# Last quarter's shared partial sums of the MLP down projection: scaling moved to the Scalar engine, the add into the residual stream moved to accumulating GpSimd DMAs, and the transpose pipeline of the stream rescheduled around them

A Trainium2 kernel in raw Bass, reviewed for correctness before it was run.

## The reference

~~~python
import math
import jax, jax.numpy as jnp
from jax import lax
import numpy as np
D_MODEL = 2048
BATCH = 1
SEQ = 256
DEPTH = 2
N_A = DEPTH // 2
N_B = DEPTH - N_A
DA_HEADS = 8
DA_HEAD_DIM = 128
DA_ROT = DA_HEAD_DIM // 4
DA_QKV = 3 * DA_HEADS * 2 * DA_HEAD_DIM
MLA_HEADS = 16
Q_LORA = 384
KV_LORA = 512
QK_NOPE = 128
QK_ROPE = 64
V_DIM = 128
D_FF = 4 * D_MODEL
ROPE_THETA = 500000.0
Q_BLOCK = 128
NORM_EPS = 1e-6
SUBLN_EPS = 1e-5
kernel_name = "yoco_diffattn_mla_hybrid"
def rms_norm(x, g, eps=NORM_EPS):
    xf = x.astype(jnp.float32)
    y = xf * lax.rsqrt(jnp.mean(xf * xf, axis=-1, keepdims=True) + eps)
    return (y * g.astype(jnp.float32)).astype(x.dtype)
def rope_cos_sin(positions, rot_dim, dtype):
    inv = ROPE_THETA ** (-jnp.arange(0, rot_dim, 2, dtype=jnp.float32) / rot_dim)
    ang = positions.astype(jnp.float32)[..., None] * inv
    return jnp.cos(ang).astype(dtype), jnp.sin(ang).astype(dtype)
def apply_rope(x, cos, sin):
    x1, x2 = jnp.split(x, 2, axis=-1)
    return jnp.concatenate([x1 * cos - x2 * sin, x2 * cos + x1 * sin], axis=-1)
def partial_rope(x, cos, sin, rot):
    return jnp.concatenate([apply_rope(x[..., :rot], cos, sin), x[..., rot:]], axis=-1)
def to_blocks(t):
    B, S = t.shape[:2]
    return jnp.moveaxis(t.reshape((B, S // Q_BLOCK, Q_BLOCK) + t.shape[2:]), 1, 0)
def from_blocks(t):
    t = jnp.moveaxis(t, 0, 1)
    return t.reshape((t.shape[0], t.shape[1] * t.shape[2]) + t.shape[3:])
def causal_softmax(s, blk_idx, seq):
    q_pos = blk_idx * Q_BLOCK + jnp.arange(Q_BLOCK)
    mask = jnp.arange(seq)[None, :] <= q_pos[:, None]
    return jax.nn.softmax(jnp.where(mask, s, -jnp.inf), axis=-1)
def diff_attention_core(q1, q2, k1, k2, v, lam):
    S = q1.shape[1]
    scale = DA_HEAD_DIM ** -0.5
    def block(args):
        qa, qb, i = args
        s1 = jnp.einsum('bqhd,bkhd->bhqk', qa, k1, preferred_element_type=jnp.float32) * scale
        s2 = jnp.einsum('bqhd,bkhd->bhqk', qb, k2, preferred_element_type=jnp.float32) * scale
        a = causal_softmax(s1, i, S) - lam * causal_softmax(s2, i, S)
        return jnp.einsum('bhqk,bkhe->bqhe', a.astype(v.dtype), v)
    out = lax.map(block, (to_blocks(q1), to_blocks(q2), jnp.arange(S // Q_BLOCK)))
    return from_blocks(out)
def diff_attention(h, w_qkv, lam_vecs, subln_g, w_o, cos, sin, layer_idx):
    B, S, _ = h.shape
    n_qk = DA_HEADS * 2 * DA_HEAD_DIM
    q, k, v = jnp.split(h @ w_qkv, [n_qk, 2 * n_qk], axis=-1)
    c, s_ = cos[:, :, None, :], sin[:, :, None, :]
    q = partial_rope(q.reshape(B, S, 2 * DA_HEADS, DA_HEAD_DIM), c, s_, DA_ROT)
    k = partial_rope(k.reshape(B, S, 2 * DA_HEADS, DA_HEAD_DIM), c, s_, DA_ROT)
    q = q.reshape(B, S, DA_HEADS, 2, DA_HEAD_DIM)
    k = k.reshape(B, S, DA_HEADS, 2, DA_HEAD_DIM)
    v = v.reshape(B, S, DA_HEADS, 2 * DA_HEAD_DIM)
    lam_init = 0.8 - 0.6 * math.exp(-0.3 * layer_idx)
    lv = lam_vecs.astype(jnp.float32)
    lam = jnp.exp(jnp.sum(lv[0] * lv[1])) - jnp.exp(jnp.sum(lv[2] * lv[3])) + lam_init
    o = diff_attention_core(q[..., 0, :], q[..., 1, :], k[..., 0, :], k[..., 1, :], v, lam)
    o = rms_norm(o, subln_g, eps=SUBLN_EPS) * (1.0 - lam_init)
    return o.reshape(B, S, DA_HEADS * 2 * DA_HEAD_DIM) @ w_o
def shared_latent_kv(x, kv_in_norm_g, w_dkv, kv_norm_g, w_ukv, cos, sin):
    B, S, _ = x.shape
    kv_a = rms_norm(x, kv_in_norm_g) @ w_dkv
    c_kv = rms_norm(kv_a[..., :KV_LORA], kv_norm_g)
    k_rope = apply_rope(kv_a[..., KV_LORA:], cos, sin)
    kv = (c_kv @ w_ukv).reshape(B, S, MLA_HEADS, QK_NOPE + V_DIM)
    return kv[..., :QK_NOPE], k_rope, kv[..., QK_NOPE:]
def mla_core(q_nope, q_rope, k_nope, k_rope, v):
    S = q_nope.shape[1]
    scale = (QK_NOPE + QK_ROPE) ** -0.5
    def block(args):
        qn, qr, i = args
        s = (jnp.einsum('bqhd,bkhd->bhqk', qn, k_nope, preferred_element_type=jnp.float32)
             + jnp.einsum('bqhr,bkr->bhqk', qr, k_rope, preferred_element_type=jnp.float32)) * scale
        p = causal_softmax(s, i, S)
        return jnp.einsum('bhqk,bkhd->bqhd', p.astype(v.dtype), v)
    out = lax.map(block, (to_blocks(q_nope), to_blocks(q_rope), jnp.arange(S // Q_BLOCK)))
    return from_blocks(out)
def mla_attention(h, w_dq, q_norm_g, w_uq, w_o, k_nope, k_rope, v, cos, sin):
    B, S, _ = h.shape
    cq = rms_norm(h @ w_dq, q_norm_g)
    q = (cq @ w_uq).reshape(B, S, MLA_HEADS, QK_NOPE + QK_ROPE)
    q_rope = apply_rope(q[..., QK_NOPE:], cos[:, :, None, :], sin[:, :, None, :])
    o = mla_core(q[..., :QK_NOPE], q_rope, k_nope, k_rope, v)
    return o.reshape(B, S, MLA_HEADS * V_DIM) @ w_o
def sq_relu_mlp(h, w_up, w_down):
    return jnp.square(jax.nn.relu(h @ w_up)) @ w_down
def setup_inputs(seed: int = 0) -> dict:
    key = jax.random.key(seed)
    ks = jax.random.split(key, 24)
    f32 = jnp.float32
    def w(k, shape, fan_in):
        return jax.random.normal(k, shape, f32) * (fan_in ** -0.5)
    def gain(k, shape):
        return 1.0 + 0.02 * jax.random.normal(k, shape, f32)
    return {
        "x": jax.random.normal(ks[0], (BATCH, SEQ, D_MODEL), f32),
        "positions": jnp.broadcast_to(jnp.arange(SEQ, dtype=jnp.int32), (BATCH, SEQ)),
        "a_norm_g": gain(ks[1], (N_A, D_MODEL)),
        "a_w_qkv": w(ks[2], (N_A, D_MODEL, DA_QKV), D_MODEL),
        "a_lambda": 0.1 * jax.random.normal(ks[3], (N_A, 4, DA_HEAD_DIM), f32),
        "a_subln_g": gain(ks[4], (N_A, 2 * DA_HEAD_DIM)),
        "a_w_o": w(ks[5], (N_A, DA_HEADS * 2 * DA_HEAD_DIM, D_MODEL), DA_HEADS * 2 * DA_HEAD_DIM),
        "kv_in_norm_g": gain(ks[6], (D_MODEL,)),
        "w_dkv": w(ks[7], (D_MODEL, KV_LORA + QK_ROPE), D_MODEL),
        "kv_norm_g": gain(ks[8], (KV_LORA,)),
        "w_ukv": w(ks[9], (KV_LORA, MLA_HEADS * (QK_NOPE + V_DIM)), KV_LORA),
        "b_norm_g": gain(ks[10], (N_B, D_MODEL)),
        "b_w_dq": w(ks[11], (N_B, D_MODEL, Q_LORA), D_MODEL),
        "b_q_norm_g": gain(ks[12], (N_B, Q_LORA)),
        "b_w_uq": w(ks[13], (N_B, Q_LORA, MLA_HEADS * (QK_NOPE + QK_ROPE)), Q_LORA),
        "b_w_o": w(ks[14], (N_B, MLA_HEADS * V_DIM, D_MODEL), MLA_HEADS * V_DIM),
        "mlp_norm_g": gain(ks[15], (DEPTH, D_MODEL)),
        "w_up": w(ks[16], (DEPTH, D_MODEL, D_FF), D_MODEL),
        "w_down": w(ks[17], (DEPTH, D_FF, D_MODEL), D_FF),
        "final_norm_g": gain(ks[18], (D_MODEL,)),
    }
def reference(x, positions, a_norm_g, a_w_qkv, a_lambda, a_subln_g, a_w_o,
              kv_in_norm_g, w_dkv, kv_norm_g, w_ukv,
              b_norm_g, b_w_dq, b_q_norm_g, b_w_uq, b_w_o,
              mlp_norm_g, w_up, w_down, final_norm_g):
    cos_a, sin_a = rope_cos_sin(positions, DA_ROT, x.dtype)
    cos_b, sin_b = rope_cos_sin(positions, QK_ROPE, x.dtype)
    k_nope = k_rope = v = None
    for l in range(DEPTH):
        if l < N_A:
            x = x + diff_attention(rms_norm(x, a_norm_g[l]), a_w_qkv[l], a_lambda[l],
                                   a_subln_g[l], a_w_o[l], cos_a, sin_a, l)
        else:
            j = l - N_A
            if j == 0:
                k_nope, k_rope, v = shared_latent_kv(x, kv_in_norm_g, w_dkv, kv_norm_g,
                                                     w_ukv, cos_b, sin_b)
            x = x + mla_attention(rms_norm(x, b_norm_g[j]), b_w_dq[j], b_q_norm_g[j],
                                  b_w_uq[j], b_w_o[j], k_nope, k_rope, v, cos_b, sin_b)
        x = x + sq_relu_mlp(rms_norm(x, mlp_norm_g[l]), w_up[l], w_down[l])
    return rms_norm(x, final_norm_g)
_drawn_inputs = setup_inputs
def setup_inputs(seed=0):
    import zlib
    import numpy as np
    out = dict(_drawn_inputs(seed))
    spreads = {}
    factors = {'a_subln_g': 4.101,
     'kv_in_norm_g': 8.0,
     'kv_norm_g': 8.0,
     'b_norm_g': 8.0,
     'b_q_norm_g': 8.0,
     'mlp_norm_g': 2.714,
     'final_norm_g': 2.868}
    for name, (base, spread) in spreads.items():
        noise = np.random.default_rng([zlib.crc32(name.encode()), seed]).standard_normal(out[name].shape)
        drawn = base * np.exp(spread * noise) if base else spread * noise
        out[name] = __import__('jax').numpy.asarray(drawn.astype(out[name].dtype))
    for name, factor in factors.items():
        out[name] = (out[name] * factor).astype(out[name].dtype)
    return out
~~~

## The kernel before

This version passed the check below.

Parts that the change does not touch are left out, as marked.

~~~python
from contextlib import ExitStack
import concourse.bass as bass
import numpy as np
from concourse import mybir
F32 = mybir.dt.float32
F32R = mybir.dt.float32r
I32 = mybir.dt.int32
ALU = mybir.AluOpType
ACT = mybir.ActivationFunctionType
AX = mybir.AxisListType
P = 128
SEQ, D = 256, 2048
TT = SEQ // P
KC = D // P
NB = 512
DFF = 4 * D
DA_HEADS, DA_DIM, DA_ROT = 8, 128, 32
MLA_HEADS, Q_LORA, KV_LORA, NOPE, ROPE, VDIM = 16, 384, 512, 128, 64, 128
THETA = 500000.0
EPS, SUB_EPS = 1e-6, 1e-5
LAM_INIT = 0.2
DA_SCALE = float(DA_DIM) ** -0.5
MLA_SCALE = float(NOPE + ROPE) ** -0.5
MASKED = -3.0e38
KEYS = P + 2 * P
DA_PAIRS = DA_HEADS // 2
QUARTERS = DFF // D
JB = D // NB
MLA_PAIRS = MLA_HEADS // 2
MLA_GROUPS = MLA_HEADS // 4
MLA_CHUNKS = (4, 3, 3, 4)
B_QKV = 0
B_WO = B_QKV + 3 * DA_PAIRS
B_MLP = [B_WO + JB, 0]
B_DKV = B_MLP[0] + 2 * JB * QUARTERS
B_RQ = B_DKV + 1
B_MLA = B_RQ + 1
B_BWO = B_MLA + MLA_GROUPS
B_MLP[1] = B_BWO + JB
B_END = B_MLP[1] + 2 * JB * QUARTERS
U_UP, U_QUARTER = JB // 2, JB
U_WO = (2 * DA_PAIRS, DA_PAIRS)
U_MLP = [(U_WO[0] + 2, U_WO[1] + 2), None]
U_DKV = (U_MLP[0][0] + U_QUARTER * QUARTERS, U_MLP[0][1] + U_QUARTER * QUARTERS)
U_MLA = (U_DKV[0] + 1, U_DKV[1] + 1)
U_BWO = (U_MLA[0] + 2 * MLA_GROUPS, U_MLA[1] + 2 * MLA_GROUPS)
U_MLP[1] = (U_BWO[0] + 2, U_BWO[1] + 2)
FIRST = 8
G_A, G_MLP, G_KVIN, G_B, G_KV, G_Q, G_SUB, G_END, G_PAD = 0, (16, 32), 48, 64, 80, 84, 87, 89, 96
FORMS = ("B22", "T1", "B21", "B11", "T2", "T3", "T4")
IN_EXTRA = ("T1", "B11", "T3")
SHARED = ("T1", "B11", "T2", "T3")
IN_RING = ("B22", "B21", "T2", "T4")
DOWN_FIRST = ((0, 0), (0, 1), (1, 0), (1, 1))
DOWN_LAST = ((0, 3), (1, 3))
SUMS = {"T1": 1, "T3": 2, "T2": 3, "T4": 4}
def groups_of(l):
    made = [("up", l, 0, 1)]
    for q in range(QUARTERS - 1):
        made += [("first", l, q), ("down", l, q, 0), ("down", l, q, 1), ("up", l, q + 1, 0), ("up", l, q + 1, 1)]
    return made + [("first", l, QUARTERS - 1)]
GROUP = {key: n for n, key in enumerate(groups_of(0) + groups_of(1))}
SHARE = {key: n for n, key in enumerate(key for key in GROUP if key[0] != "down" or key[3] == 0)}
UP_PAIR = {key: n for n, key in enumerate(key for key in GROUP if key[0] == "up")}
DOWN_SHARE = {key: n for n, key in enumerate(key for key in SHARE if key[0] != "up" and key[2] < QUARTERS - 1)}
FORM_SETS = 2 + 2 * (QUARTERS - 1)
def extra_number(group, form):
    return 3 * group + IN_EXTRA.index(form)
V_INIT, V_WO, V_MLP0, V_BWO, V_MLP1 = 0, 4, 8, 12, 16
TWO_PI = 2 * np.pi
def twelve_bit_parts(value, n):
    parts = []
    for _ in range(n):
        e = np.floor(np.log2(abs(value))) - 11
        part = np.trunc(value / 2.0 ** e) * 2.0 ** e
        parts.append(float(part))
        value -= part
    return parts
def rope_frequencies():
    a = np.float32(THETA) ** (-np.arange(0, DA_ROT, 2, dtype=np.float32) / np.float32(DA_ROT))
    b = np.float32(THETA) ** (-np.arange(0, ROPE, 2, dtype=np.float32) / np.float32(ROPE))
    return np.tile(np.concatenate([a, b]).astype(np.float32)[None], (P, 1))
def gain_columns(inputs):
# ... lines 84 to 90 left out
def trunk(nc, x, positions, a_w_qkv, a_lambda, a_w_o, w_dkv, w_ukv, b_w_dq, b_w_uq, b_w_o, w_up, w_down,
# ... lines 92 to 94 left out
    W_QKV, W_O, W_BO = chunked(a_w_qkv[0]), chunked(a_w_o[0]), chunked(b_w_o[0])
    W_UP = [chunked(w_up[l]) for l in range(2)]
    W_DOWN = [chunked(w_down[l]) for l in range(2)]
    W_DKV, W_DQ, W_UKV, W_UQ = chunked(w_dkv), chunked(b_w_dq[0]), chunked(w_ukv), chunked(b_w_uq[0])
    x_tok = x[0].rearrange("(t p) n -> p t n", p=P)
    out_tok = out[0].rearrange("(t p) n -> p t n", p=P)
    with ExitStack() as ctx:
        def sb(name, shape, dt=F32):
            return ctx.enter_context(nc.sbuf_tensor(name, shape, dt))
        def psum(name, shape):
            return ctx.enter_context(nc.psum_tensor(name, shape, F32))
        def sem(name):
            return ctx.enter_context(nc.semaphore(name))
# ... lines 108 to 273 left out
        sq_done = sem("sq_done")
        sqT_done = sem("sqT_done")
        sq_moves = sem("sq_moves")
        g_high_in = sem("g_high_in")
        hid_hi = sem("hid_hi")
        hid_lo = sem("hid_lo")
        act_rebuilt = sem("act_rebuilt")
        form_step = sem("form_step")
        form_hi = sem("form_hi")
        form_lo = sem("form_lo")
        w_summed = sem("w_summed")
        extra_hi_ready = sem("extra_hi_ready")
        extra_lo_ready = sem("extra_lo_ready")
        pe_extra = sem("pe_extra")
        shared_copied = sem("shared_copied")
        shared_sums = sem("shared_sums")
        shared_scaled = sem("shared_scaled")
        shared_added = sem("shared_added")
        last_added = sem("last_added")
        relu_done = sem("relu_done")
        lat_ss = sem("lat_ss")
        lat_ms = sem("lat_ms")
        lat_rs = sem("lat_rs")
        ckv_ready = sem("ckv_ready")
        latT_done = sem("latT_done")
        latT_hi = sem("latT_hi")
        latT_lo = sem("latT_lo")
        krT_ready = sem("krT_ready")
        xg_ready = sem("xg_ready")
        y2_ready = sem("y2_ready")
        out_ready = [sem("out_ready0"), sem("out_ready1")]
        block = ctx.enter_context(nc.Block())
        @block.sync
        def _(sp):
            def quad(b, r, src, first=False, later=0):
                if not first:
                    sp.wait_ge(lo_ready, 8 * b + 2 * r - 6 + later)
                sp.dma_start(raw[:, r, 0:src.shape[1], 0:src.shape[2]], src).then_inc(raw_ready[r], 16)
# ... lines 312 to 346 left out
            for j in range(JB):
                sp.dma_start(xs[:, :, NB * j:NB * j + NB], x_tok[:, :, NB * j:NB * j + NB]).then_inc(x_in, 16)
            with sp.Fori(1, DA_PAIRS) as p:
                qkv(p, False)
            with sp.Fori(0, JB) as j:
                whole(B_WO + j, W_O, NB * j)
            def mlp(l):
                def up(q, j):
                    whole(B_MLP[l] + 2 * JB * q + j, W_UP[l], D * q + NB * j)
                def down(q, j):
# ... lines 357 to 407 left out
            W_K, W_V = (W_UKV.rearrange("p c (h a n) -> p c h a n", a=2, n=P)[:, :, :, a, :] for a in range(2))
            W_UQH = W_UQ.rearrange("p c (h n) -> p c h n", n=NOPE + ROPE)
# ... lines 410 to 425 left out
            for t in range(TT):
                for j in range(3 - t):
                    sp.wait_ge(out_ready[t], j + 1)
                    col = NB * (j if j < 2 else 3)
                    y = y_last[:, t, :] if j == 2 else xs[:, t, col:col + NB]
                    sp.dma_start(out_tok[:, t, col:col + NB], y).then_inc(out_done, 16)
            sp.wait_ge(out_done, 16 * JB * TT)
        @block.gpsimd
        def _(pool):
# ... lines 435 to 445 left out
            def stream_scale(t):
                pool.wait_ge(xstat, 2 * t + 2)
                nc.gpsimd.tensor_tensor(rs[:, t, :], xms2[:, t, :], neg_half[:, 0:TT], ALU.pow).then_inc(rs_ready, 1)
            def sub_norm(p):
                pool.wait_ge(oms_ready, p + 1)
                nc.gpsimd.tensor_tensor(ors[:], oms[:], neg_half[:], ALU.pow).then_inc(ors_ready, 1)
            def shared_sums_added(l, key, c0):
                nth = DOWN_SHARE[key]
                q = key[2]
                for s in range(2):
                    pool.wait_ge(drained[s], 2 * (U_MLP[l][s] + U_QUARTER * q + U_UP + c0 // 2 + 1))
                pool.wait_ge(shared_scaled, 2 * nth + 2)
                for t, both in enumerate((junk[:].rearrange("p a n -> p (a n)"), o_sb[:].rearrange("p a t n -> p (a t n)"))):
                    pool.dma_start(xs[:, t, NB * c0:NB * c0 + 2 * NB], both, accum_op=ALU.add).then_inc(shared_added, 16)
            def mlp_shared(l):
                for q in range(QUARTERS - 1):
                    shared_sums_added(l, ("first", l, q), 0)
                    shared_sums_added(l, ("down", l, q, 0), 2)
            stream_scale(0)
            with pool.Fori(0, DA_PAIRS) as p:
                sub_norm(p)
            mlp_shared(0)
            stream_scale(2)
            for k in range(2):
                pool.wait_ge(lat_ms, k + 1)
                nc.gpsimd.tensor_tensor(lrs[:, k, :], lms[:, k, :], neg_half[:, 0:TT], ALU.pow).then_inc(lat_rs, 1)
            mlp_shared(1)
            for t in range(TT):
                pool.wait_ge(xstat, 11 + 2 * t)
                nc.gpsimd.tensor_tensor(rs[:, 4, t:t + 1], xms2[:, 4, t:t + 1], neg_half[:, 0:1], ALU.pow).then_inc(rs_ready, 1)
        @block.tensor
        def _(pe):
            mm, tr = nc.tensor.matmul, nc.tensor.transpose
            def wait_bank(s, uses, bank):
                if not (isinstance(uses, int) and uses == 0):
                    pe.wait_ge(drained[s], 2 * uses - 1 + bank)
            def half_tok(b, hf, s, op, n=NB, chunks=2, first=False, last=False, uses=0, by_tile=False, within=None,
# ... lines 483 to 883 left out
        def _(act):
            fn = nc.scalar.activation
            def split(b, hf, kind=None, slot=None):
# ... lines 887 to 909 left out
                done.then_inc(hi_ready, 1)
            def body(b, asides=None, kind=None, nxt=None, end=11):
                for hf in range(3, end):
                    if hf < 8:
# ... lines 914 to 920 left out
            def x_squares(v, s, uses):
                j = v % JB
                for t in range(TT):
                    act.wait_ge(drained[s], 2 * uses + t - 1)
                    act.wait_ge(xsq, 2 * v + t - 1)
                    fn(junk[:, t, :], xs[:, t, NB * j:NB * j + NB], ACT.Square,
                       accum_out=xss[:, v // JB, t, j:j + 1]).then_inc(xsq, 1)
            def x_move(v):
                act.wait_ge(x_turns, v - JB + 1)
                act.wait_ge(xT_lo, 4 * v)
                for a in range(4):
                    act.dma_start(quads_moved[:, :, a, :], quads[32 * a:32 * a + 32, :]).then_inc(x_moves, 16)
            def x_hi(v, gain):
                act.wait_ge(x_moves, 64 * (v - JB) + 64)
                c = JB * (v % JB)
# ... lines 936 to 993 left out
            def drain_v(b, t):
                if t:
                    used(b)
                else:
                    act.wait_ge(bank0_done, b + 1)
                fn(v_hl[:, 0, t, :], acc[0][:, t, :], ACT.Copy, scale=rs[:, 0, t:t + 1]).then_inc(v_hi, 1)
            def both(b0, n=2):
                return sides[:, b0:b0 + n, :].rearrange("p b (h t) -> p (b h) t", h=2)
            def copy_q(p, turned):
                act.wait_ge(qkT_done, 2 * p + 1)
                fn(q_first[:], turned[:, :, 0:P], ACT.Copy)
                fn(q_hi, turned[:, :, P:SEQ], ACT.Copy).then_inc(qkT_ready, 1)
            def copy_k(p):
                act.wait_ge(qkT_done, 2 * p + 2)
                fn(k_first[:], both(2)[:, :, 0:P], ACT.Copy)
                fn(k_hi, both(2), ACT.Copy).then_inc(qkT_ready, 1)
            def exps(maps_before, maps, banks, scale):
                for m in maps:
# ... lines 1012 to 1015 left out
                    done.then_inc(exp_done, 1)
            def copy_attnT(p, turned):
                for h in range(2):
                    act.wait_ge(attnT_done, 2 * p + h + 1)
                    fn(attnT_hl[:, 0, h, :], turned[h][:, 0:KEYS], ACT.Copy).then_inc(attnT_ready, 1)
            def o_squares(p):
                for h in range(2):
# ... lines 1023 to 1027 left out
            def o_scale(p):
# ... lines 1029 to 1032 left out
                done.then_inc(o_ready[1], 1)
            def o_hi(p, turned):
                for h in range(2):
                    act.wait_ge(oT_done, 2 * p + h + 1)
# ... lines 1037 to 1113 left out
            def mlp(l, v_in, v_out, nxt, squares_from):
                u = U_MLP[l]
                def hid_high(q, j):
                    act.wait_ge(sq_moves, 64 * (JB * (QUARTERS * l + q) + j) + 64)
                    fn(opB[:, 4 * j:4 * j + 4, 0, :].rearrange("p f (a n) -> p f a n", n=32), sqT,
                       ACT.Copy).then_inc(hid_hi, 1)
# ... lines 1120 to 1129 left out
                def square_first(q, i):
                    act.wait_ge(drained[1], 2 * (u[1] + U_QUARTER * q + i) + 2)
                    fn(squares, turn_order(up_sq.rearrange("p t n -> p (t n)")), ACT.Relu).then_inc(relu_done, 2)
                    act.wait_ge(relu_done, 4 * UP_PAIR["up", l, q, i] + 2)
                    square()
                def square_second(q, i):
                    for t in range(TT):
                        act.wait_ge(drained[0], 2 * (u[0] + U_QUARTER * q + i) + t + 1)
                        fn(squares[:, 4 * t:4 * t + 4], turn_order(up_shared[2 * t + 1]), ACT.Relu).then_inc(relu_done, 1)
                    act.wait_ge(relu_done, 4 * UP_PAIR["up", l, q, i] + 4)
                    square()
                def form_high(made, nth):
# ... lines 1142 to 1145 left out
                def copy_shared():
                    for k in range(4):
                        fn(down_shared[k], side[k], ACT.Copy).then_inc(shared_copied, 1)
                def scale_shared(key):
                    act.wait_ge(shared_sums, 4 * SHARE[key] + 4)
                    act.wait_ge(rs_ready, 2 * l + 2)
                    for t, both in enumerate((junk[:].rearrange("p a n -> p (a n)"), o_sb[:].rearrange("p a t n -> p (a t n)"))):
                        fn(both, both, ACT.Copy, scale=rs[:, 2 * l + 1, t:t + 1]).then_inc(shared_scaled, 1)
                def seven(group, b, hf0, own, other, between):
                    (o, o_loads), (t, t_loads) = own, other
# ... lines 1156 to 1194 left out
                def pair(q):
# ... lines 1196 to 1205 left out
                    split(b + 2, 1)
                    act.wait_ge(shared_added, 32 * DOWN_SHARE["first", l, q] + 32)
                    copy_shared()
                    split(b + 2, 2)
                def up_pair(q, i, after):
# ... lines 1211 to 1219 left out
                    if after == "down":
                        between = {"B22": lambda: scale_shared(("down", l, q - 1, 0))}
                    seven(GROUP["up", l, q, i], b, 6, (3, b), (0, b + 1), between)
                    for hf in range(2, 6):
                        split(b + 1, hf)
                    act.wait_ge(pe_halves, 8 * b + 10)
                    if after == "down":
                        act.wait_ge(shared_added, 32 * DOWN_SHARE["down", l, q - 1, 0] + 32)
                    for k in range(4):
                        fn(up_shared[k], side[k], ACT.Copy).then_inc(shared_copied, 1)
# ... lines 1230 to 1233 left out
                    split(b + 2, 1)
                    split(b + 2, 2)
                def last_gains():
                    act.wait_ge(hid_lo, 2 * JB * 2 * QUARTERS)
                    act.dma_start(g_high, final_norm_g[D // 2:D].partition_broadcast(P)).then_inc(g_high_in, 16)
                body(B_MLP[l], {4: lambda: x_move(v_in + JB - 1), 7: lambda: x_hi(v_in + JB - 1, G_MLP[l])})
                drain_up(0)
                body(B_MLP[l] + 1, {3: lambda: form_high(x_forms[0], FORM_SETS * l), 6: lambda: hid_high(0, 0)})
                drain_up(1)
                up_pair(0, 1, "plain")
                for q in range(QUARTERS - 1):
                    first_down(q)
                    pair(q)
                    up_pair(q + 1, 0, "down")
                    up_pair(q + 1, 1, "up")
                q = QUARTERS - 1
                first_down(q)
                def first_squares():
                    act.wait_ge(last_added, 2 * l + 2)
                    for j in range(2):
                        s = (j + 1) % 2
                        x_squares(squares_from + j, s, u[s] + U_QUARTER * q + U_UP + 1)
                for j in range(2, JB):
                    b, s = B_MLP[l] + 2 * JB * q + JB + j, (j + 1) % 2
                    asides = {}
                    if v_out is not None and j == 2:
                        asides = {6: lambda: x_move(v_out), 9: lambda: x_hi(v_out, None)}
                    elif v_out is not None:
                        asides = {3: lambda: x_move(v_out + 1), 6: lambda: x_hi(v_out + 1, None),
                                  7: lambda: x_move(v_out + 2), 10: lambda: x_hi(v_out + 2, None)}
                    elif j == 2:
                        asides = {5: last_gains}
                    if j == 2:
                        asides[8] = first_squares
                    if l == 1 and j == JB - 1:
                        for hf in range(3, 8):
                            split(b, hf)
                    else:
                        body(b, asides, nxt=nxt if j == JB - 1 else None)
                        x_squares(squares_from + j, s, u[s] + U_QUARTER * q + U_UP + j // 2 + 1)
            def last_squares(t):
                if t == 0:
                    act.wait_ge(x_last, 1)
                    fn(junk[:, 0, :], xs[:, 0, D - NB:D], ACT.Square, accum_out=xss[:, 4, 0, JB - 1:JB]).then_inc(xsq, 1)
                    return
                for k in range(2):
                    act.wait_ge(x_last, k + 3)
                    fn(junk[:, 1, last_cols[k]], xs[:, 1, D - NB + SEQ * k:D - NB + SEQ * (k + 1)], ACT.Square,
                       accum_out=xss_part[:, k:k + 1]).then_inc(xsq, 1)
            mlp(0, V_WO, V_MLP0, "dkv", V_MLP0)
            def latent(k, b, s, dst, n, c0):
                act.wait_ge(rs_ready, 3)
                used(b)
                for t in range(TT):
                    fn(dst[:, t, 0:n], acc[s][:, t, 0:n], ACT.Copy, scale=rs[:, 2, t:t + 1]).then_inc(drained[s], 1)
                for t in range(TT):
                    act.wait_ge(drained[s], 2 * U_DKV[s] + t + 1)
                    if k:
                        act.wait_ge(lat_ss, t + 1)
                    fn(junk[:, t, 0:n - c0], dst[:, t, c0:n], ACT.Square,
                       accum_out=lss[:, k, t:t + 1]).then_inc(lat_ss, 1)
            def ckv_scaled():
# ... lines 1296 to 1391 left out
            for t in range(TT):
                act.wait_ge(rs_ready, 5 + t)
                act.wait_ge(xg_ready, 5 + t)
                y = xs[:, t, 2 * NB:3 * NB]
                fn(y, y, ACT.Copy, scale=rs[:, 4, t:t + 1]).then_inc(y2_ready, 1)
                act.wait_ge(y2_ready, t + 1)
                act.dma_start(out_tok[:, t, 2 * NB:3 * NB], y).then_inc(out_done, 16)
# ... lines 1399 to 1403 left out
        def _(dve):
            tt_, ts_, stt = nc.vector.tensor_tensor, nc.vector.tensor_scalar, nc.vector.scalar_tensor_tensor
            def split(b, hf, kind=None):
# ... lines 1407 to 1422 left out
                done.then_inc(lo_ready, 1)
            def body(b, asides=None, kind=None, nxt=None, end=11):
                for hf in range(3, end):
                    if hf < 8:
# ... lines 1427 to 1441 left out
            def x_turn(v, s, added):
# ... lines 1443 to 1450 left out
                done.then_inc(x_turns, 1)
            def x_lo(v, gain):
                c = JB * (v % JB)
                high, low = (opA[:, c:c + 4, i, :].rearrange("p f (a n) -> p f a n", n=32) for i in range(2))
# ... lines 1455 to 1462 left out
            def stream_stats(t, squared):
# ... lines 1464 to 1467 left out
                if squared:
                    dve.wait_ge(xstat, 2 * t + 2)
                    nc.vector.reciprocal(rs[:, t, :], xms2[:, t, :]).then_inc(rs_ready, 1)
            n_trig = [0]
            def step(ins):
# ... lines 1473 to 1534 left out
            def first_split(c, ready, done):
                dve.wait_ge(ready, c // 2 + 1)
                tt_(wlo[:, c, :], raw[:, c // 4, c % 4, :], whi[:, c, :].bitcast(F32), ALU.subtract).then_inc(done, 1)
            nc.vector.memset(junk[:, 0, 0:P], 0.0).then_inc(zeros_ready, 1)
            for c in range(FIRST):
                x_first_chunk(c)
# ... lines 1541 to 1568 left out
            def softmax_bias(maps_before, m, bank, scale):
# ... lines 1570 to 1575 left out
                ts_(bias[:, m, :], nmax[:, m, :], -scale, None, ALU.mult).then_inc(bias_ready, 1)
            def both(b0, n=2):
                return sides[:, b0:b0 + n, :].rearrange("p b (h t) -> p (b h) t", h=2)
            def q_turn(p, tokens):
# ... lines 1580 to 1583 left out
            def o_turn(p, tokens):
# ... lines 1585 to 1587 left out
                if 3 in tokens:
                    done.then_inc(oT_done, 2)
            def q_low(p, turned):
                dve.wait_ge(qkT_ready, 2 * p + 1)
                tt_(q_lo, turned[:, :, P:SEQ], q_hi.bitcast(F32), ALU.subtract).then_inc(qkT_lo, 1)
            def k_low(p):
                dve.wait_ge(qkT_ready, 2 * p + 2)
                tt_(k_lo, both(2), k_hi.bitcast(F32), ALU.subtract).then_inc(qkT_lo, 1)
            def attn_turn(p, tokens):
                dve.wait_ge(attn_ready, 4 * p + 4)
# ... lines 1598 to 1603 left out
                if 3 in tokens:
                    done.then_inc(attnT_done, 2)
            def da_attnT_lo(p, turned):
                for h in range(2):
                    dve.wait_ge(attnT_ready, 2 * p + h + 1)
# ... lines 1609 to 1634 left out
            def o_scale(p):
# ... lines 1636 to 1638 left out
                done.then_inc(o_ready[0], 1)
            def o_lo(p, turned):
                for h in range(2):
                    dve.wait_ge(opB_hi, 4 * p + 2 * h + 2)
# ... lines 1643 to 1724 left out
            def add_product(b, s, uses, cols):
                used(b)
                for t in range(TT):
                    tt_(xs[:, t, cols], acc[s][:, t, :], xs[:, t, cols], ALU.add).then_inc(drained[s], 1)
            def out_proj(b0, uses, v0, gain):
                add_product(b0, 1, uses[1], slice(0, NB))
# ... lines 1731 to 1739 left out
            def mlp(l, v_in, v_out, nxt):
# ... lines 1741 to 1748 left out
                def hid_low(q, j):
# ... lines 1750 to 1752 left out
                    tt_(low, sqT, high.bitcast(F32), ALU.subtract).then_inc(hid_lo, 2)
                def combine(share, parts):
                    dve.wait_ge(shared_copied, 4 * share + 4)
                    p1, p5, q6, p7 = parts
                    for k, (o, a, b, op) in enumerate(((q6, q6, p1, ALU.subtract), (p5, p5, q6, ALU.add),
                                                       (q6, p7, q6, ALU.subtract), (p7, p5, p7, ALU.subtract))):
                        if k:
                            dve.wait_ge(shared_sums, 4 * share + k)
                        tt_(o, a, b, op).then_inc(shared_sums, 1)
                def sum_first(q, i):
                    dve.wait_ge(shared_sums, 4 * SHARE["up", l, q, i] + 3)
                    dve.wait_ge(sq_moves, 64 * (JB * (QUARTERS * l + q) + 2 * i))
                    if q and i == 0:
                        dve.wait_ge(shared_added, 32 * DOWN_SHARE["down", l, q - 1, 0] + 32)
                    tt_(up_sq, acc[1][:], junk[:], ALU.add).then_inc(drained[1], 2)
                def sum_second(q, i):
                    used(B_MLP[l] + 2 * JB * q + 2 * i + 1)
                    dve.wait_ge(shared_sums, 4 * SHARE["up", l, q, i] + 4)
                    for t in range(TT):
                        part = up_shared[2 * t + 1]
# ... lines 1773 to 1779 left out
                def add_scaled(b, s, prior, cols):
# ... lines 1781 to 1784 left out
                    for t in range(TT):
                        stt(out=xs[:, t, cols], in0=acc[s][:, t, :], scalar=rs[:, 2 * l + 1, t:t + 1],
                            in1=xs[:, t, cols], op0=ALU.mult, op1=ALU.add).then_inc(drained[s], 1)
                def form_sums(whole, nth):
                    n = 4 * nth
# ... lines 1790 to 1856 left out
                def first_down(q):
# ... lines 1858 to 1865 left out
                    def after_first():
                        split(b, 6)
                        form_low(down_form(0), down_set(q, 0))
                    seven(GROUP[key], b + 1, 0, (0, b + 1), (1, b + 1), 8 * b + 3,
                          {"first sum": after_first, "second sum": lambda: split(b, 7), "B11": lambda: hid_low(q, JB - 1)})
                    split(b + 1, 4)
                    if q < QUARTERS - 1:
                        form_sums(sqT, down_set(q, 1))
                    split(b + 1, 5)
                    split(b + 1, 6)
                    if q < QUARTERS - 1:
                        form_low(down_form(1), down_set(q, 1))
                    split(b + 1, 7)
                    split(b + 2, 0)
                    if q:
                        dve.wait_ge(shared_added, 32 * DOWN_SHARE["first", l, q - 1] + 32)
                    dve.wait_ge(pe_halves, 8 * b + 14)
                    add_scaled(None, 1, 2 * uses[1], slice(0, NB))
                    split(b + 2, 1)
                    split(b + 2, 2)
                    add_scaled(b + 1, 0, 2 * uses[0], slice(NB, 2 * NB))
                def pair(q):
                    b = B_MLP[l] + 2 * JB * q + JB + 2
                    uses = [u[s] + U_QUARTER * q + U_UP + 1 for s in range(2)]
                    seven(GROUP["down", l, q, 0], b, 4, (2, b), (3, b), 8 * b + 3, {"first sum": lambda: split(b, 3),
                                                                                          "T2": lambda: combine(SHARE["first", l, q], down_shared)})
                    split(b + 1, 0)
                    seven(GROUP["down", l, q, 1], b + 1, 2, (1, b + 1), (2, b + 1), 8 * b + 8,
                          {"first sum": lambda: split(b + 1, 1)})
                    split(b + 1, 6)
                    split(b + 1, 7)
                    if q:
                        dve.wait_ge(shared_added, 32 * DOWN_SHARE["down", l, q - 1, 0] + 32)
                    dve.wait_ge(pe_halves, 8 * b + 14)
                    add_scaled(None, 1, 2 * uses[1], slice(2 * NB, 3 * NB))
                    for hf in range(3):
                        split(b + 2, hf)
                    add_scaled(b + 1, 0, 2 * uses[0], slice(3 * NB, 4 * NB))
                def last_share_added():
                    key = ("first", l, QUARTERS - 1)
                    dve.wait_ge(shared_sums, 4 * SHARE[key] + 4)
                    for s in range(2):
                        dve.wait_ge(drained[s], 2 * (u[s] + U_QUARTER * (QUARTERS - 1) + U_UP + 1))
                    for t, both in enumerate((junk[:].rearrange("p a n -> p (a n)"), o_sb[:].rearrange("p a t n -> p (a t n)"))):
                        stt(out=xs[:, t, 0:2 * NB], in0=both, scalar=rs[:, 2 * l + 1, t:t + 1],
                            in1=xs[:, t, 0:2 * NB], op0=ALU.mult, op1=ALU.add).then_inc(last_added, 1)
                def up_pair(q, i, follows):
                    b = B_MLP[l] + 2 * JB * q + 2 * i
                    if follows == "up":
                        sum_second(q, i - 1)
                    split(b, 3)
                    def after_first():
                        up_turn(q, 2 * i - 1)
                        split(b, 4)
                        if follows == "up":
                            hid_low(q, 2 * i - 2)
                    after = {"first sum": after_first, "second sum": lambda: split(b, 5), "T4": lambda: hid_low(q, 2 * i - 1)}
                    if follows == "down":
                        combine(SHARE["down", l, q - 1, 0], down_shared)
                        split(b, 4)
                        after = {"first sum": lambda: split(b, 5)}
                    seven(GROUP["up", l, q, i], b, 6, (3, b), (0, b + 1), 8 * b + 3, after)
                    for hf in range(2, 6):
                        split(b + 1, hf)
                    combine(SHARE["up", l, q, i], up_shared)
                    split(b + 1, 6)
                    sum_first(q, i)
                    split(b + 1, 7)
                    up_turn(q, 2 * i)
                    for hf in range(3):
                        split(b + 2, hf)
                body(B_MLP[l], {7: lambda: x_lo(v_in + JB - 1, G_MLP[l]), 8: lambda: stream_stats(2 * l + 1, True),
                                9: x_form_sums})
                body(B_MLP[l] + 1, {3: lambda: up_turn(0, 0), 4: lambda: form_low(x_forms, FORM_SETS * l), 6: lambda: hid_low(0, 0)})
                up_pair(0, 1, "plain")
                for q in range(QUARTERS - 1):
                    sum_second(q, 1)
                    first_down(q)
                    pair(q)
                    up_pair(q + 1, 0, "down")
                    up_pair(q + 1, 1, "up")
                q = QUARTERS - 1
                sum_second(q, 1)
                first_down(q)
                def turned(j):
                    s = (j + 1) % 2
                    dve.wait_ge(last_added, 2 * l + 2)
                    x_turn(v_out + j, s, 2 * (u[s] + U_QUARTER * q + U_UP + j // 2 + 1))
                def share_added():
                    last_share_added()
                    if v_out is not None:
                        turned(0)
                def second_turned():
                    x_lo(v_out, None)
                    turned(1)
                def third_turned():
                    turned(2)
                    x_lo(v_out + 1, None)
                def weighted():
                    with_norm_weight(0)
                    with_norm_weight(1)
                for j in range(2, JB):
                    b, s = B_MLP[l] + 2 * JB * q + JB + j, (j + 1) % 2
                    asides = {}
                    if j == 2:
                        asides = {3: lambda: combine(SHARE["first", l, q], down_shared), 4: share_added,
                                  10: weighted if l else second_turned}
                    elif l == 0:
                        asides = {6: third_turned, 10: lambda: x_lo(v_out + 2, None)}
                    if l == 1 and j == JB - 1:
                        for hf in range(3, 8):
                            split(b, hf)
                            if hf == 4:
                                with_norm_weight(j - 1)
                        continue
                    body(b, asides, nxt=nxt if j == JB - 1 else None)
                    add_scaled(b, s, 2 * (u[s] + U_QUARTER * q + U_UP + j // 2), slice(NB * j, NB * j + NB))
                    if v_out is not None and j == JB - 1:
                        turned(j)
            mlp(0, V_WO, V_MLP0, "dkv")
            def latent_stats(k, width):
                dve.wait_ge(lat_ss, 2 * k + 2)
                ts_(lms[:, k, :], lss[:, k, :], 1.0 / width, EPS, ALU.mult, ALU.add).then_inc(lat_ms, 1)
            def latent_lo(buf, c0, n, bank, before, gain):
                for c in range(n):
                    dve.wait_ge(latT_hi, before + min(n, 2 * (c // 2) + 2))
                    b, col = bank(c)
                    stt(out=buf[:, c0 + c, 1, :], in0=b[:, col:col + SEQ], scalar=gains[:, gain + c:gain + c + 1],
                        in1=buf[:, c0 + c, 0, :].bitcast(F32), op0=ALU.mult, op1=ALU.subtract).then_inc(latT_lo, 1)
            body(B_DKV, {7: lambda: x_lo(V_MLP0 + JB - 1, None), 8: lambda: stream_stats(2, False)},
                 kind="dkv", nxt="rq")
            latent_stats(0, KV_LORA)
# ... lines 1998 to 2110 left out
            def with_gain(t, part, k):
                columns = slice(D - NB + part.start, D - NB + part.stop)
                dve.wait_ge(x_last, k)
                tt_(y_last[:, t, part], xs[:, t, columns], g_columns(JB - 1)[:, part], ALU.mult).then_inc(xg_ready, 1)
            def scaled(t, squares, most, k):
                dve.wait_ge(xsq, 2 * (V_MLP1 + JB - 1) + k)
# ... lines 2117 to 2120 left out
                for y in (xs[:, t, 0:NB], xs[:, t, NB:2 * NB], y_last[:, t, :]):
                    ts_(y, y, rs[:, 4, t:t + 1], None, ALU.mult).then_inc(out_ready[t], 1)
            add_last(0, acc[0][:, 0, :], slice(0, NB), 1)
            with_gain(0, slice(0, NB), 1)
# ... lines 2125 to 2135 left out
_INS = ["x", "positions", "a_w_qkv", "a_lambda", "a_w_o", "w_dkv", "w_ukv", "b_w_dq", "b_w_uq", "b_w_o", "w_up",
        "w_down", "final_norm_g"]
def kernel(**inputs):
# ... lines 2139 to 2143 left out
    for name in _INS + list(laid_out):
        a = np.ascontiguousarray(laid_out[name] if name in laid_out else inputs[name])
        arrays[f"in_{name}"] = a
        args.append(nc.dram_tensor(f"in_{name}", a.shape, mybir.dt.from_np(a.dtype), kind="ExternalInput").ap())
    arrays["in_freqs"] = rope_frequencies()
    args.append(nc.dram_tensor("in_freqs", (P, 48), F32, kind="ExternalInput").ap())
    args.append(nc.dram_tensor("out_0", (1, SEQ, D), F32, kind="ExternalOutput").ap())
# ... lines 2151 to 2154 left out
~~~

## The change

The last quarter's shared sums were scaled and added into `xs` by two large Vector-engine operations. The change sends them down the path the other quarters already use: the Scalar engine scales `junk` and `o_sb`, then two accumulating GpSimd DMAs add them to columns 0 to 1023. The added stream is available later than before. The turn, move, high and low steps that build the next transposed activations are therefore shifted to later asides of the last two weight blocks.

~~~diff
--- before.py
+++ after.py
@@ -61,9 +61,9 @@
     return made + [("first", l, QUARTERS - 1)]
 GROUP = {key: n for n, key in enumerate(groups_of(0) + groups_of(1))}
 SHARE = {key: n for n, key in enumerate(key for key in GROUP if key[0] != "down" or key[3] == 0)}
 UP_PAIR = {key: n for n, key in enumerate(key for key in GROUP if key[0] == "up")}
-DOWN_SHARE = {key: n for n, key in enumerate(key for key in SHARE if key[0] != "up" and key[2] < QUARTERS - 1)}
+DOWN_SHARE = {key: n for n, key in enumerate(key for key in SHARE if key[0] != "up")}
 FORM_SETS = 2 + 2 * (QUARTERS - 1)
 def extra_number(group, form):
     return 3 * group + IN_EXTRA.index(form)
 V_INIT, V_WO, V_MLP0, V_BWO, V_MLP1 = 0, 4, 8, 12, 16
@@ -288,9 +288,8 @@
         shared_copied = sem("shared_copied")
         shared_sums = sem("shared_sums")
         shared_scaled = sem("shared_scaled")
         shared_added = sem("shared_added")
-        last_added = sem("last_added")
         relu_done = sem("relu_done")
         lat_ss = sem("lat_ss")
         lat_ms = sem("lat_ms")
         lat_rs = sem("lat_rs")
@@ -460,8 +459,9 @@
             def mlp_shared(l):
                 for q in range(QUARTERS - 1):
                     shared_sums_added(l, ("first", l, q), 0)
                     shared_sums_added(l, ("down", l, q, 0), 2)
+                shared_sums_added(l, ("first", l, QUARTERS - 1), 0)
             stream_scale(0)
             with pool.Fori(0, DA_PAIRS) as p:
                 sub_norm(p)
             mlp_shared(0)
@@ -1248,24 +1248,30 @@
                     up_pair(q + 1, 1, "up")
                 q = QUARTERS - 1
                 first_down(q)
                 def first_squares():
-                    act.wait_ge(last_added, 2 * l + 2)
+                    act.wait_ge(shared_added, 32 * DOWN_SHARE["first", l, q] + 32)
                     for j in range(2):
                         s = (j + 1) % 2
                         x_squares(squares_from + j, s, u[s] + U_QUARTER * q + U_UP + 1)
+                def last_share():
+                    scale_shared(("first", l, q))
+                def first_moved():
+                    x_hi(v_out, None)
+                    x_move(v_out + 1)
+                def second_moved():
+                    x_hi(v_out + 1, None)
                 for j in range(2, JB):
                     b, s = B_MLP[l] + 2 * JB * q + JB + j, (j + 1) % 2
                     asides = {}
                     if v_out is not None and j == 2:
-                        asides = {6: lambda: x_move(v_out), 9: lambda: x_hi(v_out, None)}
+                        asides = {5: last_share, 10: lambda: x_move(v_out)}
                     elif v_out is not None:
-                        asides = {3: lambda: x_move(v_out + 1), 6: lambda: x_hi(v_out + 1, None),
-                                  7: lambda: x_move(v_out + 2), 10: lambda: x_hi(v_out + 2, None)}
+                        asides = {4: first_moved, 6: second_moved, 8: lambda: x_move(v_out + 2), 10: lambda: x_hi(v_out + 2, None)}
                     elif j == 2:
-                        asides = {5: last_gains}
+                        asides = {4: last_gains, 5: last_share}
                     if j == 2:
-                        asides[8] = first_squares
+                        asides[9] = first_squares
                     if l == 1 and j == JB - 1:
                         for hf in range(3, 8):
                             split(b, hf)
                     else:
@@ -1900,16 +1906,8 @@
                     add_scaled(None, 1, 2 * uses[1], slice(2 * NB, 3 * NB))
                     for hf in range(3):
                         split(b + 2, hf)
                     add_scaled(b + 1, 0, 2 * uses[0], slice(3 * NB, 4 * NB))
-                def last_share_added():
-                    key = ("first", l, QUARTERS - 1)
-                    dve.wait_ge(shared_sums, 4 * SHARE[key] + 4)
-                    for s in range(2):
-                        dve.wait_ge(drained[s], 2 * (u[s] + U_QUARTER * (QUARTERS - 1) + U_UP + 1))
-                    for t, both in enumerate((junk[:].rearrange("p a n -> p (a n)"), o_sb[:].rearrange("p a t n -> p (a t n)"))):
-                        stt(out=xs[:, t, 0:2 * NB], in0=both, scalar=rs[:, 2 * l + 1, t:t + 1],
-                            in1=xs[:, t, 0:2 * NB], op0=ALU.mult, op1=ALU.add).then_inc(last_added, 1)
                 def up_pair(q, i, follows):
                     b = B_MLP[l] + 2 * JB * q + 2 * i
                     if follows == "up":
                         sum_second(q, i - 1)
@@ -1948,31 +1946,24 @@
                 sum_second(q, 1)
                 first_down(q)
                 def turned(j):
                     s = (j + 1) % 2
-                    dve.wait_ge(last_added, 2 * l + 2)
+                    dve.wait_ge(shared_added, 32 * DOWN_SHARE["first", l, q] + 32)
                     x_turn(v_out + j, s, 2 * (u[s] + U_QUARTER * q + U_UP + j // 2 + 1))
-                def share_added():
-                    last_share_added()
-                    if v_out is not None:
-                        turned(0)
-                def second_turned():
+                def first_lowered():
                     x_lo(v_out, None)
-                    turned(1)
-                def third_turned():
                     turned(2)
-                    x_lo(v_out + 1, None)
                 def weighted():
                     with_norm_weight(0)
                     with_norm_weight(1)
                 for j in range(2, JB):
                     b, s = B_MLP[l] + 2 * JB * q + JB + j, (j + 1) % 2
                     asides = {}
                     if j == 2:
-                        asides = {3: lambda: combine(SHARE["first", l, q], down_shared), 4: share_added,
-                                  10: weighted if l else second_turned}
+                        asides = {3: lambda: combine(SHARE["first", l, q], down_shared),
+                                  10: weighted if l else lambda: turned(0)}
                     elif l == 0:
-                        asides = {6: third_turned, 10: lambda: x_lo(v_out + 2, None)}
+                        asides = {3: lambda: turned(1), 5: first_lowered, 7: lambda: x_lo(v_out + 1, None), 10: lambda: x_lo(v_out + 2, None)}
                     if l == 1 and j == JB - 1:
                         for hf in range(3, 8):
                             split(b, hf)
                             if hf == 4:
~~~

## The check

The check is the build for the chip, then a run in the instruction-level simulator with its race detector on. The run must end, and the outputs must be finite and agree with the reference within bounds. The ways it can end:

A. it passes
B. a data race: two accesses to the same memory (SBUF, PSUM or DRAM) that nothing orders, a PSUM bank conflict among them
C. a semaphore race: a wait that different increments can meet, or an increment or clear that is not ordered with a wait and can change what the wait sees
D. deadlock or hang: instructions wait on each other for ever, whether the build finds the cycle, the simulator stops, or the run times out
E. NaN or inf turns up in an output or on the way
F. wrong values: finite, but they differ from the reference by more than the check allows
G. a read of memory that was never written or still holds another tile's data, or an access out of bounds
H. the build refuses the kernel: no space, an operand or instruction that the hardware rules do not allow, or a check of the builder such as low-precision accumulation
I. the chip stops the program with an error

## The review, before the run

**Numbering.** `DOWN_SHARE` now has seven keys per layer, so `("first", 0, 3)` is 6 and layer 1 starts at 7. Pool issues them in that order because the new call follows the loop in `mlp_shared`. `shared_scaled` reaches 2·6+2 = 14 and `shared_added` reaches 32·6+32 = 224, matching the waits. All users index by key, so layer 1 shifts consistently.

**xs columns 0 to 1023.** Pool waits on `drained[s]` with the value the removed `last_share_added` used. `first_down`'s two `add_scaled` calls are therefore done before the accumulate. The later `add_scaled` calls write columns from 1024 on, which are disjoint. `turned` and `first_squares` both wait on `shared_added`. In layer 1, `with_norm_weight` has to follow the squares, which follow that wait. Its body is not shown, so a small doubt remains.

**junk and o_sb.** The DMAs read them. The Scalar engine overwrites `junk` in `x_squares` only after `first_squares` has waited for `shared_added`. `scale_shared` waits for all four `shared_sums`. The next pair of DMAs cannot start before a later `scale_shared`, so increments of two shares do not mix.

**Block j = 2.** Vector runs `combine` at 3, Scalar runs `last_share` at 5 and `first_squares` at 9. Vector runs `turned(0)` at 10 and Scalar runs `x_move(v_out)` at 10. Each wait looks back to the same or an earlier aside. This is safe.

**Block j = 3, layer 0.** This is the least trusted place. With `v_out` = 8 the asides are:

- Scalar: 4 is `x_hi(8)` then `x_move(9)`; 6 is `x_hi(9)`; 8 is `x_move(10)`.
- Vector: 3 is `turned(1)`; 5 is `x_lo(8)` then `turned(2)`; 7 is `x_lo(9)`.

`x_move(v)` runs `act.wait_ge(xT_lo, 4 * v)` before its DMAs. With four counts per column block, `x_move(9)` needs 36, which means `x_lo(8)` has finished. That guard protects the single `quads_moved` buffer. `x_lo(8)` now sits at Vector aside 5, one step after the Scalar aside that waits for it.

The two engines are tied by the weight splits. Scalar's `split(b, hf)` raises `hi_ready`. Vector's split of the same half subtracts that high part and raises `lo_ready`, so it cannot run ahead of Scalar.

- If asides run after their split, Scalar stops in aside 4 before `split(b, 5)`. Vector needs that split before its aside 5.
- If asides run before their split, Scalar stops before `split(b, 4)`, and Vector needs that one before its aside 5.

Both give the same cycle. Scalar waits for `xT_lo` ≥ 36, which only Vector's `x_lo(8)` supplies. Vector waits for `hi_ready`, which only Scalar's next split supplies. SP and PE then starve on `lo_ready`.

The old schedule avoided this. `x_lo(v_out)` ran at Vector aside 10 of j = 2, before `x_move(v_out + 1)` at Scalar aside 3 of j = 3. `x_lo(v_out + 1)` at 6 preceded `x_move(v_out + 2)` at 7. The new second pair, Vector 7 before Scalar 8, still respects that order; only the first pair is reversed.

The escape would be Scalar running asides after the split while Vector runs them before. The bodies are partly hidden. The hand-written last block runs `split(b, hf)` and then `if hf == 4: with_norm_weight(j - 1)`, which points to "after" on Vector.

**Other points.** `turned(1)` at Vector 3 needs `x_move(8)` from Scalar aside 10 of j = 2, so it is fine. `last_gains` moves from aside 5 to 4 but keeps its `hid_lo` wait. The accumulate stays on the GpSimd queue, which the Trainium skill's DMA page requires. No new shapes or dtypes appear. The new scale-then-add differs from the fused operation only by rounding.

Chances: A 0.11, B 0.03, C 0.02, D 0.79, E 0.01, F 0.02, G 0.01, H 0.01, I 0.00.

Forecast: D

## The result

The version deadlocked.

~~~text
DeadlockException: Deadlock detected!
simulate(): machine quiescent with 44 timeline(s) still parked — deadlock:
  core 0 I-1219: parked on SemWait { wait: SyncWait { sync_type: semaphore, id: 157, ant_name: Some("xstat"), wait_mode: sem_ge_imm, wait_value: Some(6), wait_reg: None }, receive_overhead_ns: 35 }
  core 0 I-1221: parked on DeviceAcquire { device: Engine { engine: Pool, component: WAIT_STAGE }, role: OTHER, parts: DeviceParts { mask: 65535, mode: 0 } }
  core 0 I-1223: parked on DeviceAcquire { device: Engine { engine: Pool, component: WAIT_STAGE }, role: OTHER, parts: DeviceParts { mask: 65535, mode: 0 } }
  core 0 I-1226: parked on DeviceAcquire { device: Engine { engine: Pool, component: WAIT_STAGE }, role: OTHER, parts: DeviceParts { mask: 65535, mode: 0 } }
  core 0 I-12875: parked on SemWait { wait: SyncWait { sync_type: semaphore, id: 154, ant_name: Some("xT_lo"), wait_mode: sem_ge_imm, wait_value: Some(36), wait_reg: None }, receive_overhead_ns: 4 }
  core 0 I-16799: parked on SemWait { wait: SyncWait { sync_type: semaphore, id: 144, ant_name: Some("hi_ready"), wait_mode: sem_ge_imm, wait_value: Some(382), wait_reg: None }, receive_overhead_ns: 7 }
  core 0 I-16800: parked on DeviceAcquire { device: Engine { engine: DVE, component: WAIT_STAGE }, role: OTHER, parts: DeviceParts { mask: 65535, mode: 0 } }
  core 0 I-5982: parked on DeviceAcquire { device: Engine { engine: PE, component: WAIT_STAGE }, role: OTHER, parts: DeviceParts { mask: 65535, mode: 0 } }
  core 0 I-5982: parked on SemWait { wait: SyncWait { sync_type: semaphore, id: 145, ant_name: Some("lo_ready"), wait_mode: sem_ge_imm, wait_value: Some(382), wait_reg: None }, receive_overhead_ns: 29 }
  core 0 I-5983: parked on DeviceAcquire { device: Engine { engine: PE, component: WAIT_STAGE }, role: OTHER, parts: DeviceParts { mask: 65535, mode: 0 } }
  core 0 I-5984: parked on DeviceAcquire { device: Engine { engine: PE, component: WAIT_STAGE }, role: OTHER, parts: DeviceParts { mask: 65535, mode: 0 } }
  core 0 I-5985: parked on DeviceAcquire { device: Engine { engine: PE, component: WAIT_STAGE }, role: OTHER, parts: DeviceParts { mask: 65535, mode: 0 } }
  core 0 I-5986: parked on DeviceAcquire { device: Engine { engine: PE, component: WAIT_STAGE }, role: OTHER, parts: DeviceParts { mask: 65535, mode: 0 } }
  core 0 I-5987: parked on DeviceAcquire { device: Engine { engine: PE, component: WAIT_STAGE }, role: OTHER, parts: DeviceParts { mask: 65535, mode: 0 } }
[cut]
~~~

## The repair

A later version passed the same check. Against the failing version:

~~~diff
--- before.py
+++ after.py
@@ -1249,30 +1249,25 @@
                 q = QUARTERS - 1
                 first_down(q)
                 def first_squares():
                     act.wait_ge(shared_added, 32 * DOWN_SHARE["first", l, q] + 32)
                     for j in range(2):
                         s = (j + 1) % 2
                         x_squares(squares_from + j, s, u[s] + U_QUARTER * q + U_UP + 1)
                 def last_share():
                     scale_shared(("first", l, q))
-                def first_moved():
-                    x_hi(v_out, None)
-                    x_move(v_out + 1)
-                def second_moved():
-                    x_hi(v_out + 1, None)
                 for j in range(2, JB):
                     b, s = B_MLP[l] + 2 * JB * q + JB + j, (j + 1) % 2
                     asides = {}
                     if v_out is not None and j == 2:
                         asides = {5: last_share, 10: lambda: x_move(v_out)}
                     elif v_out is not None:
-                        asides = {4: first_moved, 6: second_moved, 8: lambda: x_move(v_out + 2), 10: lambda: x_hi(v_out + 2, None)}
+                        asides = {4: lambda: x_hi(v_out, None), 5: lambda: x_move(v_out + 1), 7: lambda: x_hi(v_out + 1, None), 8: lambda: x_move(v_out + 2), 10: lambda: x_hi(v_out + 2, None)}
                     elif j == 2:
                         asides = {4: last_gains, 5: last_share}
                     if j == 2:
                         asides[9] = first_squares
                     if l == 1 and j == JB - 1:
                         for hf in range(3, 8):
                             split(b, hf)
                     else:
                         body(b, asides, nxt=nxt if j == JB - 1 else None)
@@ -1943,32 +1938,29 @@
                     up_pair(q + 1, 0, "down")
                     up_pair(q + 1, 1, "up")
                 q = QUARTERS - 1
                 sum_second(q, 1)
                 first_down(q)
                 def turned(j):
                     s = (j + 1) % 2
                     dve.wait_ge(shared_added, 32 * DOWN_SHARE["first", l, q] + 32)
                     x_turn(v_out + j, s, 2 * (u[s] + U_QUARTER * q + U_UP + j // 2 + 1))
-                def first_lowered():
-                    x_lo(v_out, None)
-                    turned(2)
                 def weighted():
                     with_norm_weight(0)
                     with_norm_weight(1)
                 for j in range(2, JB):
                     b, s = B_MLP[l] + 2 * JB * q + JB + j, (j + 1) % 2
                     asides = {}
                     if j == 2:
                         asides = {3: lambda: combine(SHARE["first", l, q], down_shared),
-                                  10: weighted if l else lambda: turned(0)}
+                                  9: weighted if l else lambda: turned(0)}
                     elif l == 0:
-                        asides = {3: lambda: turned(1), 5: first_lowered, 7: lambda: x_lo(v_out + 1, None), 10: lambda: x_lo(v_out + 2, None)}
+                        asides = {3: lambda: turned(1), 4: lambda: x_lo(v_out, None), 6: lambda: turned(2), 7: lambda: x_lo(v_out + 1, None), 10: lambda: x_lo(v_out + 2, None)}
                     if l == 1 and j == JB - 1:
                         for hf in range(3, 8):
                             split(b, hf)
                             if hf == 4:
                                 with_norm_weight(j - 1)
                         continue
                     body(b, asides, nxt=nxt if j == JB - 1 else None)
                     add_scaled(b, s, 2 * (u[s] + U_QUARTER * q + U_UP + j // 2), slice(NB * j, NB * j + NB))
                     if v_out is not None and j == JB - 1:
~~~

## Which parts matter

Each of these was run through the same check:

- only the part of the repair at lines 1269 to 1269 (from `asides = {4: first_moved, 6: second_moved, 8: lambda: x_move(v_out + 2`) of the failing version: passed the check
- only the part of the repair at lines 1963 to 1965 (from `10: weighted if l else lambda: turned(0)}`) of the failing version: passed the check

## Why

The fault is a reversed order between two engines in the last weight block of layer 0. In that block `b = B_MLP[0] + 2 * JB * q + JB + j` = 16 + 24 + 4 + 3 = 47, with `q` = 3 and `j` = 3. `v_out` is `V_MLP0` = 8.

**Scalar, in code order.** `split(47, 4)` comes first. Aside 4 follows, `first_moved`, which is `x_hi(8)` and then `x_move(9)`. `split(47, 5)` comes after that.

**Vector, in code order.** `split(47, 4)` comes first, then `split(47, 5)`. Aside 5 follows, `first_lowered`, which starts with `x_lo(8)`.

Before its DMAs, `x_move(9)` waits for `x_turns` and then runs `act.wait_ge(xT_lo, 4 * v)`, so it needs 36. The guard implies four counts per `x_lo`, so the last of the 36 come from `x_lo(8)`. That call stands behind Vector's `split(47, 5)`. That split waits for the high part that Scalar's `split(47, 5)` makes, which stands behind `x_move(9)`. Neither engine can go on.

The message shows both ends:

- `xT_lo` is awaited at 36, which is 4 · 9.
- `hi_ready` is awaited at 382. The load guard `lo_ready, 8 * b + 2 * r - 6 + later` implies eight halves per block, so 382 = 8 · 47 + 5 + 1, which is half 5 of block 47.
- PE waits for `lo_ready` at 382, the low part of the same half.
- Pool waits for `xstat` at 6. That is `stream_scale(2)`, after `mlp_shared(0)`, so Pool has already issued the new accumulating DMAs.

The values also settle where asides run. Vector is past 381, so Scalar finished half 4 before it stopped in aside 4. Vector stopped at half 5 without supplying `x_lo(8)`. Asides therefore run after their split on both engines.

**The repair.** Each part passed alone.

- Scalar's line gives `4: lambda: x_hi(v_out, None), 5: lambda: x_move(v_out + 1)`. Scalar now makes half 5 before it waits. Vector passes `split(47, 5)`, runs `x_lo(8)` in its own aside 5, and `xT_lo` reaches 36.
- Vector's lines give `4: lambda: x_lo(v_out, None)`. The body of `x_lo` is mostly left out; if this step needs half 4 and `x_hi(8)`, Scalar has finished or issued both before `x_move(9)`. The count arrives while Scalar waits in aside 4.

Both cure the fault and do not silence the check. The wait at 36 stays, and its producer no longer stands behind it.

Moving `weighted` and `turned(0)` from 10 to 9 lies in other blocks (`j` = 2) and is not needed with the Scalar part, which passed with it left at 10; the Vector part was run only with it at 9. Removing `first_moved`, `second_moved` and `first_lowered` is tidying.

Not settled: whether moving only `x_move(9)` from 4 to 5, with `second_moved` left at 6, would pass (not run). The shift of `turned(2)` from 5 to 6 was not run by itself either. The new path for the shared sums (`last_share`, the extra `shared_sums_added` and the renumbered `DOWN_SHARE`) is not part of the cycle. The repair keeps it and passes.

## On a chip

Yes: the cycle lies in the program order of two engines and two semaphore waits, so it does not depend on timing, and the kernel would hang on a chip until the execution timeout. This rests on the code and on the Trainium skill's page "Debugging Trainium Hangs", which gives unsatisfiable semaphore waits as a cause of kernel hangs; no chip run is shown.

## The review in hindsight

The review chose D and named the exact pair: `x_move(9)` at Scalar aside 4 needs 36, and "`x_lo(8)` now sits at Vector aside 5, one step after the Scalar aside that waits for it."

The deciding step was to put the second edge beside it. Vector's split of a half cannot run ahead of Scalar's, so one aside of difference in the wrong direction closes a cycle. Comparing the old positions, aside 10 of `j` = 2 against aside 3 of `j` = 3, showed that only the first pair had been reversed.

The order of aside and split was hidden. The review worked through both cases, named the one mixed arrangement that would escape, and used the visible last block, where `split(b, hf)` precedes `with_norm_weight(j - 1)`, as a hint. The message confirms "after" on both engines.

It did not turn the stall into a count. Half 5 of block 47 gives 8 · 47 + 6 = 382, which could have been predicted for `hi_ready`. "SP and PE then starve on `lo_ready`" is shown for PE; the printed part of the message does not show SP.

## What to carry to other kernels

When work is moved between numbered slots that two in-order engines step through together, list both engines' slots side by side. For each wait, check that its producer does not stand behind a later step that needs the waiting engine. A producer one slot later than its waiter is enough for a deadlock when the producer stands behind its slot's handshake and the waiting engine gives that handshake only after its wait. Here a part of the repair that moved the wait one slot later and a part that moved the producer one slot earlier each passed; both parts also moved neighbouring steps.
